# Rework of the second B-projection's value tiles and the residue re-order of the normalised activations, with merged bias-table loads and a longer pause in the differential-attention units

A Trainium2 kernel in Tile, reviewed for correctness before it was run.

## The reference

~~~python
import math
import jax, jax.numpy as jnp
from jax import lax
import numpy as np
D_MODEL = 1024
BATCH = 1
SEQ = 512
DEPTH = 1
HEAD_DIM = 64
DIL_GROUPS = ((128, 1), (512, 4), (2048, 16))
A_HEADS_PER_GROUP = 4
A_HEADS = A_HEADS_PER_GROUP * len(DIL_GROUPS)
A_OUT = A_HEADS_PER_GROUP * HEAD_DIM
B_HEADS = 4
B_V_DIM = 2 * HEAD_DIM
B_OUT = B_HEADS * B_V_DIM
C_HEADS = 4
C_OUT = C_HEADS * HEAD_DIM
IDX_HEADS = 8
IDX_DIM = 64
TOPK_MAX = 256
D_FF = 2816
NUM_BUCKETS = 32
MAX_DISTANCE = 2048
BIAS_HEADS = A_HEADS + B_HEADS + C_HEADS
Q_BLOCK = 128
RMS_EPS = 1e-6
A_QKV_COLS = 3 * A_HEADS * HEAD_DIM
B_QK_COLS = 4 * B_HEADS * HEAD_DIM
B_V_COLS = B_HEADS * B_V_DIM
C_COLS = C_HEADS * HEAD_DIM + 2 * HEAD_DIM
IDX_COLS = IDX_HEADS * IDX_DIM + IDX_DIM + IDX_HEADS
GATE_COLS = 3 * D_MODEL
N_IN = A_QKV_COLS + B_QK_COLS + B_V_COLS + C_COLS + IDX_COLS + GATE_COLS
SPLIT_POINTS = [A_QKV_COLS,
                A_QKV_COLS + B_QK_COLS,
                A_QKV_COLS + B_QK_COLS + B_V_COLS,
                A_QKV_COLS + B_QK_COLS + B_V_COLS + C_COLS,
                A_QKV_COLS + B_QK_COLS + B_V_COLS + C_COLS + IDX_COLS]
kernel_name = "hybrid_gated_dilated_diff_dsa_macaron"
def rms_norm(x, g):
    xf = x.astype(jnp.float32)
    y = xf * lax.rsqrt(jnp.mean(xf * xf, axis=-1, keepdims=True) + RMS_EPS)
    return (y * g.astype(jnp.float32)).astype(x.dtype)
def swiglu(x, w_gate, w_up, w_down):
    return (jax.nn.silu(x @ w_gate) * (x @ w_up)) @ w_down
def rel_bucket(dist):
    n = jnp.maximum(dist, 0)
    max_exact = NUM_BUCKETS // 2
    nf = jnp.maximum(n, 1).astype(jnp.float32)
    large = max_exact + (jnp.log(nf / max_exact) / math.log(MAX_DISTANCE / max_exact)
                         * (NUM_BUCKETS - max_exact)).astype(jnp.int32)
    large = jnp.minimum(large, NUM_BUCKETS - 1)
    return jnp.where(n < max_exact, n, large)
def dilated_window_group(q, k, v, window, dilation, bias_table):
    b, t, h, dh = q.shape
    n = t // dilation
    wn = window // dilation
    nb = -(-n // wn)
    pad = nb * wn - n
    def to_sub(z):
        z = z.reshape(b, n, dilation, h, dh).transpose(0, 2, 1, 3, 4)
        return jnp.pad(z, ((0, 0), (0, 0), (0, pad), (0, 0), (0, 0)))
    qs, ks, vs = to_sub(q), to_sub(k), to_sub(v)
    qb = qs.reshape(b, dilation, nb, wn, h, dh)
    def band(z):
        zp = jnp.pad(z, ((0, 0), (0, 0), (wn, 0), (0, 0), (0, 0))).reshape(b, dilation, nb + 1, wn, h, dh)
        return jnp.concatenate([zp[:, :, :-1], zp[:, :, 1:]], axis=3)
    kb, vb = band(ks), band(vs)
    logits = jnp.einsum('brnqhe,brnkhe->brnhqk', qb, kb).astype(jnp.float32) * (dh ** -0.5)
    a = jnp.arange(wn)[:, None]
    c = jnp.arange(2 * wn)[None, :]
    sub_dist = wn + a - c
    bias = bias_table[rel_bucket(sub_dist * dilation)].astype(jnp.float32)
    logits = logits + bias.transpose(2, 0, 1)
    key_pos = (jnp.arange(nb)[:, None] - 1) * wn + c
    mask = ((sub_dist >= 0) & (sub_dist <= wn))[None] & (key_pos >= 0)[:, None, :]
    logits = jnp.where(mask[:, None], logits, -jnp.inf)
    m = jnp.max(logits, axis=-1)
    p = jnp.exp(logits - m[..., None])
    s = jnp.sum(p, axis=-1)
    o = jnp.einsum('brnhqk,brnkhe->brnqhe', p, vb.astype(jnp.float32))
    def from_sub(z):
        z = z.reshape((b, dilation, nb * wn) + z.shape[4:])[:, :, :n]
        z = jnp.moveaxis(z, 1, 2)
        return z.reshape((b, t) + z.shape[3:])
    return from_sub(o), from_sub(jnp.swapaxes(m, 3, 4)), from_sub(jnp.swapaxes(s, 3, 4))
def dilated_attention(q, k, v, bias_table):
    outs = []
    for g, (w, d) in enumerate(DIL_GROUPS):
        sl = slice(g * A_HEADS_PER_GROUP, (g + 1) * A_HEADS_PER_GROUP)
        outs.append(dilated_window_group(q[:, :, sl], k[:, :, sl], v[:, :, sl], w, d, bias_table[:, sl]))
    m_all = jnp.stack([m for _, m, _ in outs])
    scale = jnp.exp(m_all - jnp.max(m_all, axis=0))
    num = sum(scale[g][..., None] * outs[g][0] for g in range(len(DIL_GROUPS)))
    den = sum(scale[g] * outs[g][2] for g in range(len(DIL_GROUPS)))
    return num / den[..., None]
def diff_attention(qs, ks, v, lam, bias_table):
    t = qs.shape[1]
    dh = qs.shape[-1]
    outs = []
    for start in range(0, t, Q_BLOCK):
        end = start + Q_BLOCK
        logits = jnp.einsum('bqmhe,bkmhe->bmhqk', qs[:, start:end], ks[:, :end]).astype(jnp.float32) * (dh ** -0.5)
        dist = jnp.arange(start, end)[:, None] - jnp.arange(end)[None, :]
        bias = bias_table[rel_bucket(dist)].astype(jnp.float32).transpose(2, 0, 1)
        logits = jnp.where(dist >= 0, logits + bias, -jnp.inf)
        p = jax.nn.softmax(logits, axis=-1)
        w = p[:, 0] - lam * p[:, 1]
        outs.append(jnp.einsum('bhqk,bkhe->bqhe', w, v[:, :end].astype(jnp.float32)))
    return jnp.concatenate(outs, axis=1)
def dsa_attention(q, k, v, q_idx, k_idx, w_idx, bias_table):
    t = q.shape[1]
    dh = q.shape[-1]
    k_sel = min(TOPK_MAX, t // 4)
    gather = jax.vmap(lambda z, i: z[i])
    outs = []
    for start in range(0, t, Q_BLOCK):
        end = start + Q_BLOCK
        n_sel = min(k_sel, end)
        qpos = jnp.arange(start, end)
        raw = jnp.einsum('bqhe,bke->bqhk', q_idx[:, start:end], k_idx[:, :end]).astype(jnp.float32) * (IDX_DIM ** -0.5)
        score = jnp.einsum('bqh,bqhk->bqk', w_idx[:, start:end].astype(jnp.float32) * (IDX_HEADS ** -0.5),
                           jax.nn.relu(raw))
        score = jnp.where(jnp.arange(end)[None, :] <= qpos[:, None], score, -jnp.inf)
        top_val, top_idx = lax.top_k(score, n_sel)
        valid = jnp.isfinite(top_val)
        k_g = gather(k[:, :end], top_idx)
        v_g = gather(v[:, :end], top_idx)
        logits = jnp.einsum('bqhe,bqne->bhqn', q[:, start:end], k_g).astype(jnp.float32) * (dh ** -0.5)
        bias = bias_table[rel_bucket(qpos[None, :, None] - top_idx)].astype(jnp.float32)
        logits = jnp.where(valid[:, None], logits + jnp.moveaxis(bias, 3, 1), -jnp.inf)
        p = jax.nn.softmax(logits, axis=-1)
        outs.append(jnp.einsum('bhqn,bqne->bqhe', p, v_g.astype(jnp.float32)))
    return jnp.concatenate(outs, axis=1)
def token_mixer(h, w_in, qk_gain, diff_lambda, diff_out_norm, w_branch_a, w_branch_b, w_branch_c,
                w_out, rel_bias, layer_idx):
    b, t, _ = h.shape
    proj = h @ w_in
    a_qkv, b_qk, b_v, c_qkv, ix, gates = jnp.split(proj, SPLIT_POINTS, axis=-1)
    a_qkv = a_qkv.reshape(b, t, 3, A_HEADS, HEAD_DIM)
    qa = rms_norm(a_qkv[:, :, 0], qk_gain[0, 0])
    ka = rms_norm(a_qkv[:, :, 1], qk_gain[0, 1])
    o_a = dilated_attention(qa, ka, a_qkv[:, :, 2], rel_bias[:, :A_HEADS])
    o_a = o_a.reshape(b, t, A_OUT).astype(h.dtype)
    b_qk = b_qk.reshape(b, t, 4, B_HEADS, HEAD_DIM)
    qb = rms_norm(b_qk[:, :, 0:2], qk_gain[1, 0])
    kb = rms_norm(b_qk[:, :, 2:4], qk_gain[1, 1])
    lam_init = 0.8 - 0.6 * math.exp(-0.3 * layer_idx)
    lv = diff_lambda.astype(jnp.float32)
    lam = jnp.exp(jnp.sum(lv[0] * lv[1])) - jnp.exp(jnp.sum(lv[2] * lv[3])) + lam_init
    o_b = diff_attention(qb, kb, b_v.reshape(b, t, B_HEADS, B_V_DIM), lam, rel_bias[:, A_HEADS:A_HEADS + B_HEADS])
    o_b = rms_norm(o_b, diff_out_norm) * (1.0 - lam_init)
    o_b = o_b.reshape(b, t, B_OUT).astype(h.dtype)
    qc = rms_norm(c_qkv[..., :C_HEADS * HEAD_DIM].reshape(b, t, C_HEADS, HEAD_DIM), qk_gain[2, 0])
    kc = rms_norm(c_qkv[..., C_HEADS * HEAD_DIM:C_HEADS * HEAD_DIM + HEAD_DIM], qk_gain[2, 1])
    vc = c_qkv[..., C_HEADS * HEAD_DIM + HEAD_DIM:]
    q_idx = ix[..., :IDX_HEADS * IDX_DIM].reshape(b, t, IDX_HEADS, IDX_DIM)
    k_idx = ix[..., IDX_HEADS * IDX_DIM:IDX_HEADS * IDX_DIM + IDX_DIM]
    w_idx = ix[..., IDX_HEADS * IDX_DIM + IDX_DIM:]
    o_c = dsa_attention(qc, kc, vc, q_idx, k_idx, w_idx, rel_bias[:, A_HEADS + B_HEADS:])
    o_c = o_c.reshape(b, t, C_OUT).astype(h.dtype)
    g = jax.nn.sigmoid(gates.reshape(b, t, 3, D_MODEL))
    y = (g[:, :, 0] * (o_a @ w_branch_a) + g[:, :, 1] * (o_b @ w_branch_b)
         + g[:, :, 2] * (o_c @ w_branch_c))
    return y @ w_out
def setup_inputs(seed: int = 0) -> dict:
    key = jax.random.key(seed)
    ks = jax.random.split(key, 20)
    f32 = jnp.float32
    def dense(k, shape, fan_in):
        return jax.random.normal(k, shape, f32) * fan_in ** -0.5
    def gain(k, shape):
        return 1.0 + 0.05 * jax.random.normal(k, shape, f32)
    return {
        "x": jax.random.normal(ks[0], (BATCH, SEQ, D_MODEL), f32),
        "rel_bias": 0.5 * jax.random.normal(ks[1], (NUM_BUCKETS, BIAS_HEADS), f32),
        "ffn1_norm": gain(ks[2], (DEPTH, D_MODEL)),
        "ffn1_w_gate": dense(ks[3], (DEPTH, D_MODEL, D_FF), D_MODEL),
        "ffn1_w_up": dense(ks[4], (DEPTH, D_MODEL, D_FF), D_MODEL),
        "ffn1_w_down": dense(ks[5], (DEPTH, D_FF, D_MODEL), D_FF),
        "mix_norm": gain(ks[6], (DEPTH, D_MODEL)),
        "w_in": dense(ks[7], (DEPTH, D_MODEL, N_IN), D_MODEL),
        "qk_gain": gain(ks[8], (DEPTH, 3, 2, HEAD_DIM)),
        "diff_lambda": 0.1 * jax.random.normal(ks[9], (DEPTH, 4, HEAD_DIM), f32),
        "diff_out_norm": gain(ks[10], (DEPTH, B_V_DIM)),
        "w_branch_a": dense(ks[11], (DEPTH, A_OUT, D_MODEL), A_OUT),
        "w_branch_b": dense(ks[12], (DEPTH, B_OUT, D_MODEL), B_OUT),
        "w_branch_c": dense(ks[13], (DEPTH, C_OUT, D_MODEL), C_OUT),
        "w_out": dense(ks[14], (DEPTH, D_MODEL, D_MODEL), D_MODEL),
        "ffn2_norm": gain(ks[15], (DEPTH, D_MODEL)),
        "ffn2_w_gate": dense(ks[16], (DEPTH, D_MODEL, D_FF), D_MODEL),
        "ffn2_w_up": dense(ks[17], (DEPTH, D_MODEL, D_FF), D_MODEL),
        "ffn2_w_down": dense(ks[18], (DEPTH, D_FF, D_MODEL), D_FF),
    }
def reference(x, rel_bias, ffn1_norm, ffn1_w_gate, ffn1_w_up, ffn1_w_down, mix_norm, w_in, qk_gain,
              diff_lambda, diff_out_norm, w_branch_a, w_branch_b, w_branch_c, w_out,
              ffn2_norm, ffn2_w_gate, ffn2_w_up, ffn2_w_down):
    for i in range(DEPTH):
        x = x + 0.5 * swiglu(rms_norm(x, ffn1_norm[i]), ffn1_w_gate[i], ffn1_w_up[i], ffn1_w_down[i])
        x = x + token_mixer(rms_norm(x, mix_norm[i]), w_in[i], qk_gain[i], diff_lambda[i], diff_out_norm[i],
                            w_branch_a[i], w_branch_b[i], w_branch_c[i], w_out[i], rel_bias, i)
        x = x + 0.5 * swiglu(rms_norm(x, ffn2_norm[i]), ffn2_w_gate[i], ffn2_w_up[i], ffn2_w_down[i])
    return x
_drawn_inputs = setup_inputs
def setup_inputs(seed=0):
    import zlib
    import numpy as np
    out = dict(_drawn_inputs(seed))
    spreads = {}
    factors = {'diff_lambda': 6.548, 'ffn2_norm': 3.155}
    for name, (base, spread) in spreads.items():
        noise = np.random.default_rng([zlib.crc32(name.encode()), seed]).standard_normal(out[name].shape)
        drawn = base * np.exp(spread * noise) if base else spread * noise
        out[name] = __import__('jax').numpy.asarray(drawn.astype(out[name].dtype))
    for name, factor in factors.items():
        out[name] = (out[name] * factor).astype(out[name].dtype)
    return out
~~~

## The kernel before

This version passed the check below.

Parts that the change does not touch are left out, as marked.

~~~python
import math
from contextlib import ExitStack
import numpy as np
import concourse.bass as bass
import concourse.tile as tile
from concourse import mybir
from concourse._compat import with_exitstack
from concourse.masks import make_identity
F32 = mybir.dt.float32
F32R = mybir.dt.float32r
AF = mybir.ActivationFunctionType
ALU = mybir.AluOpType
AX = mybir.AxisListType
PSUM = bass.MemoryType.PSUM
DRAM = bass.MemoryType.DRAM
SEQ, DM, HD = 512, 1024, 64
NT = SEQ // 128
KD = DM // 128
NBUCK, MAXDIST, NHEADS = 32, 2048, 20
EPS = 1e-6
NEG = -1.0e30
TAKEN = -3.0e38
TOPK = min(256, SEQ // 4)
A_Q, A_K, A_V = 0, 768, 1536
B_Q, B_K, B_V = 2304, 2816, 3328
C_Q, IDX_Q, IDX_K, GATES = 3840, 4224, 4736, 4808
C_W = 456
LAM_INIT = 0.8 - 0.6 * math.exp(-0.3 * 0)
TABW = 1024 + 256
# ... lines 30 to 48 left out
ROOM = {"p": 6, "ph": 3, "t4": 19}
class Weights:
# ... lines 51 to 62 left out
    def load(self, s):
        while self.n_load <= min(s, len(self.specs) - 1):
            raw = self.raw_pool.tile([128, 2048], F32, tag="raw", name=f"raw{self.n_load}")
# ... lines 66 to 69 left out
    def split(self, last):
        nc = self.nc
        while self.n_split <= min(last, len(self.order) - 1):
# ... lines 73 to 85 left out
            else:
                hi = self.pool.tile([128, 1024], F32R, tag="whi", name=f"whi{i}")
                lo = self.pool.tile([128, 1024], F32R, tag="wlo", name=f"wlo{i}")
# ... lines 89 to 96 left out
            elif p == len(self.specs[s][1]) - 1:
                self.load(s + self.ahead_load)
    def get(self, name, p):
        i = self.first[name, p]
        self.split(i)
# ... lines 102 to 146 left out
class Lanes:
# ... lines 148 to 173 left out
    def run(self, main):
        n = len(self.cur)
        for cost in main:
            self.now += cost
            for k in range(n):
                i = (self.turn + k) % n
                if self.step(i):
                    self.turn = i + 1
                    break
    def until(self, done):
        while not done():
            self.now += 0.3
# ... lines 186 to 194 left out
def hybrid_trunk_kernel(ctx: ExitStack, tc: tile.TileContext, x, rel_bias, ffn1_norm, ffn1_w_gate, ffn1_w_up,
# ... lines 196 to 202 left out
    const = ctx.enter_context(tc.tile_pool(name="const", bufs=1))
    rawp = ctx.enter_context(tc.tile_pool(name="rawp", bufs=2))
    wsp = ctx.enter_context(tc.tile_pool(name="wsp", bufs=4))
    big = ctx.enter_context(tc.tile_pool(name="big", bufs=19))
    big2 = ctx.enter_context(tc.tile_pool(name="big2", bufs=6))
    tmp = ctx.enter_context(tc.tile_pool(name="tmp", bufs=2))
    small = ctx.enter_context(tc.tile_pool(name="small", bufs=8))
    psum = ctx.enter_context(tc.tile_pool(name="psum", bufs=1, space=PSUM))
    dram = ctx.enter_context(tc.tile_pool(name="dram", bufs=1, space=DRAM))
    ctx.enter_context(tc.manual_schedule())
    def mm(name):
        return psum.tile([128, 512], F32, tag="mm", name=name, bufs=3)
    def sc(name):
        return psum.tile([128, 512], F32, tag="sc", name=name, bufs=3)
    def tr(name):
        return psum.tile([128, 512], F32, tag="tr", name=name, bufs=2)
    def t4(name, dt=F32):
        return big.tile([128, 1024], dt, tag="t4", name=name)
# ... lines 221 to 224 left out
    def stat(name, n):
        w = 8 if n == 5 else n
        return small.tile([128, w], F32, tag=f"st{w}", name=name, bufs=12 if w == 4 else 8)[:, :n]
    specs, plan, blocks = [], [], {}
    def add_spec(loads, parts, name, planned=True):
        specs.append((loads, parts, name))
        if planned:
            plan.extend((name, p) for p in range(len(parts)))
    def cols(w, name, c0, planned=True):
        def view(raw):
            return raw.rearrange("p (k c) -> p k c", k=8)
# ... lines 236 to 248 left out
    def ffn_specs(f):
        wg, wu, wd = ffn_w[f]
        for c in range(4):
            src = wd[c * 512:c * 512 + 512].rearrange("(k p) c -> p k c", p=128)
            blocks[f"w{f}{c}"] = Blocks(
                nc, lambda h, c=c: big2.tile([128, 4, 512], F32, tag="hT", name=f"raww{f}{c}{h}"),
# ... lines 255 to 317 left out
    W = Weights(nc, rawp, wsp, specs, plan, blocks, 2)
# ... lines 319 to 323 left out
    HALVES = slice(0, 512), slice(512, 1024)
    def load_gain(i, g, eng):
        b = t4(f"gain{i}")
        eng.dma_start(b, bass.AP(tensor=g.tensor, offset=g.offset, ap=[[0, 128], [1, DM]]))
        gain_b[i] = [b[:, h] for h in HALVES]
    gain_row = t4("gain_row")[0:1, :]
# ... lines 330 to 336 left out
    ones = tmp.tile([128, 128], F32, tag="cm", name="ones", bufs=1)[0:1, :]
    nc.gpsimd.memset(ones, 1.0)
    ident = const.tile([128, 128], F32, name="ident")
    make_identity(nc, ident)
    warm = sc("warm")
    def warm_up(n):
        for _ in range(n):
            nc.tensor.matmul(warm[:, :128], ident, ident, start=True, stop=True)
    warm_up(3)
    gain_b[0] = []
    for h in HALVES:
        gain_b[0].append((sc if h.start else mm)(f"gain0{h.start}"))
        nc.tensor.matmul(gain_b[0][-1], ones, gain_row[:, h], start=True, stop=True)
    warm_up(2)
    neghalf = const.tile([128, 8], F32, name="neghalf")
    nc.gpsimd.memset(neghalf, -0.5)
    flip = const.tile([128, 128], F32, name="flip")
    nc.gpsimd.memset(flip, 0.0)
    nc.gpsimd.affine_select(out=flip, in_=flip, pattern=[[1, 128]], compare_op=ALU.not_equal, fill=1.0,
                            base=-127, channel_multiplier=1)
    qkg = const.tile([128, 6], F32, name="qkg")
    dng = const.tile([128, 1], F32, name="dng")
    neglam = const.tile([128, 1], F32, name="neglam")
    tab = dram.tile([NHEADS, TABW], F32, name="tab")
    x1d = dram.tile([SEQ, DM], F32, name="x1d")
    g0d = dram.tile([SEQ, 264], F32, name="g0d")
    def setup_loads():
        t = {}
        g_src = qk_gain[0].rearrange("m j e -> e (m j)")
        for s in range(2):
            nc.gpsimd.dma_start(qkg[s * 64:(s + 1) * 64, :], g_src)
        nc.gpsimd.dma_start(dng, diff_out_norm[0].rearrange("(p o) -> p o", o=1))
        t["lv"] = t4("lv")
        nc.gpsimd.dma_start(t["lv"][:, :256].rearrange("p (a e) -> p a e", a=4),
                            bass.AP(tensor=diff_lambda.tensor, offset=diff_lambda.offset,
                                    ap=[[0, 128], [64, 4], [1, 64]]))
        st = t4("tabs")
        t["rb"], t["oh"] = st[:NBUCK, 0:NHEADS], st[:NBUCK, 64:704]
        t["tm"] = tmp.tile([128, TABW], F32, tag="work", name="tabm", bufs=1)[:NHEADS]
        nc.gpsimd.dma_start(t["rb"], rel_bias)
        nc.gpsimd.dma_start(t["oh"], onehot)
        nc.gpsimd.dma_start(t["tm"], tabmask)
        return t
    def setup_work(t):
# ... lines 381 to 383 left out
        lv = t["lv"][:, :256].rearrange("p (a e) -> p a e", a=4)
        pr = t["lv"][:, 256:384].rearrange("p (a e) -> p a e", a=2)
        d2, e2 = stat("lamd", 2), stat("lame", 2)
        for i in range(2):
            nc.vector.tensor_tensor(pr[:, i, :], lv[:, 2 * i, :], lv[:, 2 * i + 1, :], op=ALU.mult)
        nc.vector.tensor_reduce(d2, pr, axis=AX.X, op=ALU.add)
        nc.scalar.activation(e2, d2, AF.Exp)
        nc.vector.tensor_tensor(neglam, e2[:, 1:2], e2[:, 0:1], op=ALU.subtract)
        nc.vector.tensor_scalar(neglam, neglam, -LAM_INIT, None, op0=ALU.add)
        p0, p1, tm = tr("tab0"), tr("tab1"), t["tm"]
        nc.tensor.matmul(p0[:NHEADS, :], t["rb"], t["oh"][:, 0:512], start=True, stop=True)
        nc.tensor.matmul(p1[:NHEADS, :128], t["rb"], t["oh"][:, 512:640], start=True, stop=True)
        nc.vector.tensor_tensor(tm[:, 0:512], p0[:NHEADS, :], tm[:, 0:512], op=ALU.add)
        nc.vector.tensor_tensor(tm[:, 1024:1152], p1[:NHEADS, :128], tm[:, 1024:1152], op=ALU.add)
        nc.gpsimd.dma_start(tab, tm)
    def bias_tile(name, h0, nh, start, n):
        b = t4(name)
        v = b[:, :nh * n].rearrange("p (h n) -> p h n", h=nh)
        for h in range(nh):
            src = bass.AP(tensor=tab.tensor, offset=tab.offset + (h0 + h) * TABW + start, ap=[[1, 128], [1, n]])
            nc.scalar.dma_start(v[:, h, :], src)
        return v
    def mm3(ps, terms):
        n = len(terms)
        for i, (lh, ll, rh, rl) in enumerate(terms):
            for q, (l, r) in enumerate(((lh, rh), (lh, rl), (ll, rh))):
                nc.tensor.matmul(ps, l, r, start=i == 0 and q == 0, stop=i == n - 1 and q == 2)
                if q == 2 or ps.shape[1] == 512:
                    yield ps.shape[1] * (1 if ps.shape[1] == 512 else 3) / 2400
    def split(hi, lo, src):
        nc.scalar.activation(hi, src, AF.Copy)
        nc.vector.tensor_tensor(lo, src, hi.bitcast(F32), op=ALU.subtract)
    def rstd_of(ss, n, width, name):
        v = stat(name + "v", width)
        nc.vector.tensor_scalar(v, ss, 1.0 / n, EPS, op0=ALU.mult, op1=ALU.add)
        r = stat(name + "r", width)
        nc.gpsimd.tensor_tensor(r, v, neghalf[:, :width], op=ALU.pow)
        return r
    def new_hT(name):
        return [tuple(big2.tile([128, 4, 512], F32R, tag="hT", name=f"{name}{x}{k}") for x in "hl") for k in range(2)]
    def norm_1(t, gi):
        sq = tmp.tile([128, 1280], F32, tag="work", name=f"sq{gi}{t}", bufs=1)[:, :DM]
        ss = stat(f"ss{gi}{t}", 1)
        nc.scalar.activation(sq, xt[t], AF.Square, accum_out=ss)
        rstds[gi, t] = rstd_of(ss, DM, 1, f"nr{gi}{t}")
# ... lines 429 to 433 left out
    def norm_3(t, hT, gi, qs=(0, 1)):
        h = hs[gi, t]
        for q in qs:
            pv = tr(f"nt{gi}{t}{q}").rearrange("p (k c) -> p k c", k=4)
            for k in range(4):
                nc.tensor.transpose(pv[:, k, :], h[:, (4 * q + k) * 128:(4 * q + k + 1) * 128], ident)
            hh, hl = hT[q]
            split(hh[:, :, tok(t)], hl[:, :, tok(t)], pv)
    def hk(hT, k, s):
        return hT[k // 4][0][:, k % 4, s], hT[k // 4][1][:, k % 4, s]
    ALL = slice(0, SEQ)
    def tok(t):
        return slice(t * 128, (t + 1) * 128)
    def by_residue(rows):
        return rows.rearrange("(c r) f -> r c f", r=4)
    def to_residues(dst, i):
        return dst.rearrange("p k (r c) -> p k c r", r=4)[:, :, 32 * i:32 * i + 32, :]
    def ffn(f, hT, order, hooks, after_tile):
        aT = {}
        def mm_in(kind, p, j, ps, s):
            wh, wl = W.get(f"{kind}{f}{p}", j)
            for k, _ in enumerate(mm3(ps[:, s], [(wh[:, k, :], wl[:, k, :]) + hk(hT, k, s) for k in range(KD)])):
                if p == 10 and kind == "u" and k % 12 == 0 or p and k == 0:
                    W.bg(4 if p == 10 else 2)
        def act_g(ff, g):
            th = tmp.tile([128, 512], F32, tag="z", name=f"th{f}{ff}")
            nc.scalar.activation(th, g, AF.Tanh, scale=0.5)
            m = tmp.tile([128, 512], F32, tag="bm", name=f"m{f}{ff}")
            nc.vector.scalar_tensor_tensor(m, th, 1.0, g, op0=ALU.add, op1=ALU.mult)
            return m
        def act_u(ff, m, u):
            a = tmp.tile([128, 512], F32, tag="p", name=f"a{f}{ff}", bufs=6)
# ... lines 466 to 473 left out
            split(aT[ff][0], aT[ff][1], a)
        T1, T2 = slice(0, 256), slice(256, 512)
        firsts, late = {}, []
        def left_blocks(ff, a):
            c, pr = ff // 4, ff // 2 % 2
            plus = lambda out, l, r, op=ALU.add: nc.gpsimd.tensor_tensor(out, l, r, op=op)
            if ff % 2 == 0:
                if pr == 0:
# ... lines 482 to 506 left out
        INTO = ((0, 1, 1), (1, 1, 1)), ((1, 0, 1), (1, 1, -1)), ((0, 0, -1), (0, 1, 1)), ((0, 0, 1), (1, 1, 1)),             ((1, 1, 1),), ((0, 0, 1), (1, 0, 1)), ((0, 0, 1),)
# ... lines 508 to 529 left out
        for p in range(11):
# ... lines 531 to 566 left out
            if p in hooks:
                hooks[p]()
        parts = [W.get(f"d{f}5_{k // 2}", k % 2) for k in range(4)]
        for t in range(NT):
            down_tile(t, 18, parts, nstage.tick)
# ... lines 572 to 575 left out
    hT = new_hT("ha")
    W.sub = nc.gpsimd
    norm_1(0, 0)
    norm_2(0, 0)
# ... lines 580 to 591 left out
    def u_part(f, p):
        return lambda: W.split(W.first[f"u{f}0", p])
    lo2, hi2 = slice(0, 256), slice(256, 512)
    rest = [("u", 1, lo2), ("g", 0, hi2), ("g", 1, hi2), ("u", 0, hi2), ("u", 1, hi2)]
    order = [n0(1, 2), n0(0, 3), ("g", 0, lo2), n0(2, 2), n0(1, 3), u_part(0, 0), ("g", 1, lo2), n0(2, 3), u_part(0, 1),
# ... lines 597 to 600 left out
    def hook2():
        setup_work(setup["t"])
    hm = []
    def after1(t):
        def one():
            norm_1(t, 1)
            nc.scalar.dma_start(x1d[t * 128:(t + 1) * 128, :], xt[t])
        def three():
            if not hm:
                hm.extend(new_hT("hm"))
            norm_3(t, hm, 1)
        nstage.push(one, lambda: norm_2(t, 1), three)
    ffn(0, hT, order, {0: hook0, 1: hook2, 8: lambda: load_gain(1, mix_norm, nc.gpsimd)}, after1)
    def head_norm(ps, nh, name, then, swap):
        w = {}
        def one():
            sq = tmp.tile([128, 256], F32, tag="sq", name=name + "sq")
            nc.scalar.activation(sq[:, :nh * HD], ps, AF.Square)
            ss = stat(name + "ss", nh)
            nc.vector.tensor_reduce(ss, sq[:, :nh * HD].rearrange("p (h e) -> p h e", h=nh), axis=AX.X, op=ALU.add)
            w["r"] = rstd_of(ss, HD, nh, name)
        def two():
            qn = w["q"] = tmp.tile([128, 256], F32, tag="qn", name=name + "qn", bufs=4)
            dst = qn.rearrange("p (h m e) -> p m h e" if swap else "p (m h e) -> p m h e", h=2, m=2)
            nc.vector.tensor_tensor(dst, ps.rearrange("p (m h e) -> p m h e", h=2, m=2),
                                    w["r"].rearrange("p (m h) -> p m h", m=2).unsqueeze(3).to_broadcast([128, 2, 2, HD]),
                                    op=ALU.mult)
        pst.push(one, two, lambda: then(w["q"]))
    pst = Stages()
    def heads_T(qn, dst, t, g, name, perm):
        pv = tr(name)[:, :256].rearrange("p (a c) -> p a c", a=2)
        for a in range(2):
            nc.tensor.transpose(pv[:, a, :], qn[:, a * 128:(a + 1) * 128], perm)
        nc.scalar.activation(dst[:, :, tok(t)], pv, AF.Copy, scale=g)
    def proj_tile(parts, n, t, name):
        ps = mm(name)[:, :n]
        terms = []
        for k in range(KD):
            lh, ll = hk(hm, k, tok(t))
            w = parts[k // 4]
            terms.append((lh, ll, w[0][:, k % 4, :], w[1][:, k % 4, :]))
        yield from mm3(ps, terms)
        return ps
    C = {}
    state = {}
    def proj_c():
        C["q"] = t4p("cq")
        kk = t4p("ck")
        C["k"], C["ik"] = kk[:, 0, :], kk[:, 1, :]
        C["v"] = tmp.tile([128, NT, HD], F32, tag="cv", name="cv", bufs=1)
        C["w"] = tmp.tile([128, NT, 8], F32, tag="cw", name="cw", bufs=1)
        wn = tmp.tile([128, NT, 8], F32, tag="ast1", name="wn", bufs=1)
        def tick():
            nstage.tick()
            pst.tick()
            W.bg()
        def c_tile(t):
            ps = mm(f"c{t}")[:, :C_W]
            yield from mm3(ps, [hk(hm, k, tok(t)) + (parts[k // 2][0][:, k % 2, :], parts[k // 2][1][:, k % 2, :])
                                for k in range(KD)])
            w = {}
            def one():
                sq = tmp.tile([128, 512], F32, tag="bm", name=f"csq{t}")[:, :320]
# ... lines 664 to 669 left out
            def two():
                qn = w["q"] = tmp.tile([128, 512], F32, tag="z", name=f"cqn{t}")
# ... lines 672 to 677 left out
            def three():
                pv = tr(f"ct{t}").rearrange("p (a c) -> p a c", a=4)
                for a in range(4):
                    nc.tensor.transpose(pv[:, a, :], w["q"][:, a * 128:(a + 1) * 128], flip if a < 2 else ident)
                nc.scalar.activation(C["q"][:, :, tok(t)], pv[:, 0:2, :], AF.Copy, scale=qkg[:, 4:5])
                nc.scalar.activation(C["k"][:, tok(t)], pv[:, 2, :], AF.Copy, scale=qkg[:, 5:6])
                nc.scalar.activation(C["ik"][:, tok(t)], pv[:, 3, :], AF.Copy)
            pst.push(one, two, three)
            tick()
        parts = [W.get(f"c{p // 2}", p % 2) for p in range(4)]
        for t in range(NT):
            if t == 3:
# ... lines 690 to 692 left out
        for j in range(2):
            dst = t4p(f"iq{j}")
            C["iq"] += [dst[:, 0, :], dst[:, 1, :]]
            parts = [W.get(f"iq{j}", p) for p in range(2)]
            for t in range(NT):
                ps = yield from proj_tile(parts, 256, t, f"iq{j}{t}")
                qn = tmp.tile([128, 256], F32, tag="qn", name=f"iqs{j}{t}", bufs=4)
                nc.vector.tensor_copy(qn, ps)
# ... lines 701 to 704 left out
            if j == 0:
                pw = tr("wflip")
                nc.tensor.matmul(pw[:, :8 * NT], flip, wn.rearrange("p t h -> p (t h)"), start=True, stop=True)
                nc.vector.tensor_copy(C["w"].rearrange("p t h -> p (t h)"), pw[:, :8 * NT])
    def proj_qkv(nq, nk, nv, gq, gk, dst, name, swap=False):
        if name == "a2":
            qk, vo = (big2.tile([128, 2, 1024], F32, tag="hT", name=f"a2{x}") for x in ("qk", "vo"))
            dst["q"], dst["k"] = (qk[:, i].rearrange("p (k t) -> p k t", k=2) for i in range(2))
            dst["v"], AO[2] = (vo[:, i].rearrange("p (t c) -> p t c", t=NT) for i in range(2))
            AO[2, "st"] = tmp.tile([128, NT, 8], F32, tag="ast2", name="ast2", bufs=1)
        else:
            dst["q"] = t4p(name + "q")
            dst["k"] = t4p(name + "k")
            dst["v"] = t4(name + "v").rearrange("p (t c) -> p t c", t=NT)
        for which, wname, g in (("q", nq, gq), ("k", nk, gk)):
            parts = [W.get(wname, p) for p in range(2)]
            for t in range(NT):
                ps = yield from proj_tile(parts, 256, t, f"{name}{which}{t}")
                head_norm(ps, 4, f"{name}{which}n{t}",
                          lambda qn, which=which, t=t, g=g: heads_T(qn, dst[which], t, g, f"{name}{which}t{t}",
                                                                    flip if which == "q" else ident), swap)
                pst.tick()
                if t < 2:
                    W.bg()
        parts = [W.get(nv, p) for p in range(2)]
        for t in range(NT):
            ps = yield from proj_tile(parts, 256, t, f"{name}v{t}")
            nc.scalar.activation(dst["v"][:, t, :], ps, AF.Copy)
            pst.tick()
            if t < 2:
                W.bg()
    live = {"p": 0, "ph": 0, "t4": 6}
    def take(what, n):
        while live[what] + n > ROOM[what]:
            yield 0.3
        live[what] += n
    banks = [0.0] * 3
    def take_banks(n, time):
        while sorted(banks)[n - 1] > L.now:
            yield 0.2
        banks.sort()
        banks[:n] = [L.now + time] * n
    def need(n):
        L.until(lambda: live["t4"] + n <= ROOM["t4"])
        live["t4"] += n
    def probs(jobs, name):
        ps, zs, ps_out = {}, [], []
        used, off = {}, 512
        for j, (qT, kT, half, qs, ks, n, bias, s, neg) in enumerate(jobs):
            if half not in ps:
                ps[half], used[half] = sc(f"{name}{half}"), 0
            cut = slice(used[half], used[half] + n)
            used[half] += n
            hs = slice(64 * half, 64 * half + 64)
            nc.tensor.matmul(ps[half][:, cut], qT[hs, qs], kT[hs, ks], start=True, stop=True)
            zs.append(ps[half][:, cut])
        for j, (src, job) in enumerate(zip(zs, jobs)):
            n = job[5]
            if off + n > 512:
                z = tmp.tile([128, 512], F32, tag="z", name=f"{name}z{j}")
                p = tmp.tile([128, 512], F32, tag="p", name=f"{name}p{j}", bufs=6)
                off = 0
            c = slice(off, off + n)
            off += n
            nc.vector.tensor_tensor_reduce(z[:, c], src, job[6], op0=ALU.add, op1=ALU.min, scale=-1.0,
                                           scalar=3.0e38, accum_out=job[8])
            zs[j] = z[:, c]
            ps_out.append(p[:, c])
        for z, p, job in zip(zs, ps_out, jobs):
            nc.scalar.activation(p, z, AF.Exp, bias=job[8], scale=-1.0, accum_out=job[7])
        return ps_out
    def pv(items, evac, name):
# ... lines 777 to 779 left out
        for p, v in items:
            for i in range(len(v)):
                nc.tensor.transpose(ptv[:, k, :], p[:, i * 128:(i + 1) * 128], ident)
                k += 1
        ph = tmp.tile([128, 512], F32, tag="ph", name=name + "ph", bufs=3).rearrange("p (k c) -> p k c", k=4)
# ... lines 785 to 789 left out
        for j, (p, v) in enumerate(items):
            for i in range(len(v)):
                nc.tensor.matmul(o[:, j * dv:(j + 1) * dv], ph[:, k, :], v[i], start=i == 0, stop=i == len(v) - 1)
                k += 1
        live["ph"] -= 1
        evac(o[:, :len(items) * dv])
    def o_T(on, dst, t, g, name):
        pvw = tr(name)[:, :256].rearrange("p (a c) -> p a c", a=2)
        for a in range(2):
            nc.tensor.transpose(pvw[:, a, :], on[:, a * 128:(a + 1) * 128], flip)
        if g is None:
            split(dst[0][:, :, tok(t)], dst[1][:, :, tok(t)], pvw)
            return
        src = pvw.rearrange("p a (c r) -> p a c r", r=4)
        hi, lo = to_residues(dst[0], t), to_residues(dst[1], t)
        nc.scalar.activation(hi, src, AF.Copy, scale=g)
        if isinstance(g, float):
            nc.vector.tensor_tensor(lo, src, hi.bitcast(F32), op=ALU.subtract)
            return
        for a in range(2):
            nc.vector.scalar_tensor_tensor(lo[:, a], src[:, a], g, hi[:, a].bitcast(F32), op0=ALU.mult, op1=ALU.subtract)
    BO, biasB = {}, {}
    def unit_b(hf, B, i):
        if hf not in BO:
# ... lines 814 to 817 left out
            yield 3.0
        while BO[hf] is None:
            yield 0.3
        n = 128 * (i + 1)
        bias = biasB[hf][:, :, 384 - 128 * i:512]
        on = tmp.tile([128, 256], F32, tag="on", name=f"bon{hf}{i}", bufs=6)
        heads = [[0, 1]] if i == 0 else [[0], [1]]
        for hs in heads:
            nmn = f"b{hf}{i}{hs[0]}"
            nh, np = len(hs), 1 if i < 2 else 2
            s, neg = stat(nmn + "s", 4), stat(nmn + "m", 4)
            jobs = [(B["q"][:, h, :], B["k"][:, h, :], m, tok(i), slice(0, n), n, bias[:, h, :],
                     s[:, nh * m + a:nh * m + a + 1], neg[:, nh * m + a:nh * m + a + 1])
                    for a, h in enumerate(hs) for m in range(2)]
            yield from take("p", np)
            yield from take_banks(2, 1.0 + np)
            p = probs(jobs, nmn)
            yield 1.5 + np
            rs, cf = stat(nmn + "r", 4), stat(nmn + "c", 2)
            nc.vector.reciprocal(rs[:, :2 * nh], s[:, :2 * nh])
            nc.vector.tensor_tensor(cf[:, :nh], s[:, :nh], rs[:, nh:2 * nh], op=ALU.mult)
            nc.vector.tensor_scalar(cf[:, :nh], cf[:, :nh], neglam, None, op0=ALU.mult)
            for a in range(nh):
                nc.vector.scalar_tensor_tensor(p[2 * a], p[2 * a + 1], cf[:, a:a + 1], p[2 * a], op0=ALU.mult, op1=ALU.add)
            yield 1.5
            items = [(p[2 * a], [B["v"][:, k, 128 * h:128 * h + 128] for k in range(i + 1)]) for a, h in enumerate(hs)]
            def evac(o):
                for a, h in enumerate(hs):
                    nc.scalar.activation(on[:, 128 * h:128 * h + 128], o[:, 128 * a:128 * a + 128], AF.Copy,
                                         scale=rs[:, a:a + 1])
            yield from pv(items, evac, nmn)
            live["p"] -= np
            yield 0.5
        onv = on.rearrange("p (h e) -> p h e", h=2)
        sq = tmp.tile([128, 256], F32, tag="sq", name=f"bsq{hf}{i}")
        nc.scalar.activation(sq, on, AF.Square)
        ss = stat(f"bss{hf}{i}", 2)
        nc.vector.tensor_reduce(ss, sq.rearrange("p (h e) -> p h e", h=2), axis=AX.X, op=ALU.add)
        r = rstd_of(ss, 128, 2, f"bn{hf}{i}")
        yield 2.0
        nc.vector.tensor_tensor(onv, onv, r.unsqueeze(2).to_broadcast([128, 2, 128]), op=ALU.mult)
        yield 2.0
        o_T(on, BO[hf], i, dng, f"bot{hf}{i}")
        state["b"] = state.get("b", 0) + 1
        state[hf] = state.get(hf, 0) + 1
        if state[hf] == NT:
            live["t4"] -= 4
    work = {}
    def idx_setup():
        wk = tmp.tile([128, 1280], F32, tag="work", name="work", bufs=1)
# ... lines 868 to 871 left out
        cm = tmp.tile([128, 128], F32, tag="cm", name="cm", bufs=1)
        nc.gpsimd.memset(cm, 0.0)
        nc.gpsimd.affine_select(out=cm, in_=cm, pattern=[[-1, 128]], compare_op=ALU.is_ge, fill=NEG,
                                base=127, channel_multiplier=-1)
        for i in range(1, NT):
            nc.gpsimd.memset(work[i][:, :128 * i], 0.0)
            nc.gpsimd.tensor_copy(work[i][:, 128 * i:], cm)
    def idx_scores(i):
        n = 128 * (i + 1)
        w = work[i]
        for h0 in range(0, 8, 2):
            yield from take_banks(2, 2.0)
            ps = [sc(f"ix{i}{h0 + a}")[:, :n] for a in range(2)]
            for a in range(2):
                hs = slice(64 * a, 64 * a + 64)
                nc.tensor.matmul(ps[a], C["iq"][h0 // 2][hs, tok(i)], C["ik"][hs, :n], start=True, stop=True)
            for a in range(2):
                rl = tmp.tile([128, 512], F32, tag="z", name=f"rl{i}{h0 + a}")[:, :n]
                nc.scalar.activation(rl, ps[a], AF.Relu)
                nc.vector.scalar_tensor_tensor(w, rl, C["w"][:, i, h0 + a:h0 + a + 1], w, op0=ALU.mult, op1=ALU.add)
            yield 1.6
    def topk(i):
# ... lines 894 to 900 left out
    CO = {}
    biasC = []
    def unit_c(i):
# ... lines 904 to 909 left out
        on = tmp.tile([128, 256], F32, tag="on", name=f"con{i}", bufs=6)
        per, np = (4, 2, 2, 2)[i], (1, 1, 2, 2)[i]
        for h0 in range(0, 4, per):
            nmn = f"c{i}{h0}"
            hs = slice(h0, h0 + per)
            b = biasC[h0 // 2][:, :, 384 - 128 * i:512]
            yield from take("p", np)
            yield from take_banks(2, 1.5 + np)
            if i == 1:
                bm = tmp.tile([128, 512], F32, tag="bm", name=nmn + "bm").rearrange("p (h n) -> p h n", h=2)
                nc.vector.tensor_tensor(bm, b, work[i].unsqueeze(1).to_broadcast([128, 2, n]), op=ALU.add)
                bs = [bm[:, a, :] for a in range(per)]
            elif i:
                bs = []
                for a in range(2):
                    bs.append(tmp.tile([128, 512], F32, tag="bm", name=f"{nmn}bm{a}")[:, :n])
# ... lines 926 to 931 left out
            nc.vector.reciprocal(rs[:, hs], s[:, hs])
            def evac(o, c=slice(h0, h0 + per)):
                nh = c.stop - c.start
                if nh == 1:
# ... lines 936 to 957 left out
    def unit_a(g, A, t):
# ... lines 959 to 969 left out
        if g and g not in AO:
            AO[g] = None
            yield from take("t4", 1)
            AO[g, "st"] = tmp.tile([128, NT, 8], F32, tag=f"ast{g}", name=f"ast{g}", bufs=1)
# ... lines 974 to 978 left out
        if g == 0:
            pk = tmp.tile([128, 264], F32, tag="on", name=f"pk{t}", bufs=6)
# ... lines 981 to 1007 left out
    def merge_a(dst, r):
# ... lines 1009 to 1016 left out
        p0 = tmp.tile([128, 264], F32, tag="on", name=f"p0{r}", bufs=6)
# ... lines 1018 to 1038 left out
        on = tmp.tile([128, 256], F32, tag="on", name=f"aon{r}", bufs=6)
        o2 = tmp.tile([128, 256], F32, tag="qn", name=f"ao2{r}", bufs=4)
# ... lines 1041 to 1065 left out
    def gates(b, nk, oT, done, yh=None):
        per = 8 if nk == 2 else 4
        first = not ys
        def tanh(ps, j):
# ... lines 1070 to 1072 left out
            th = ys[j // 2][:, j % 2, :] if first else tmp.tile([128, 512], F32, tag="z", name=f"gth{b}{j}")
# ... lines 1074 to 1080 left out
        for j in range(8):
# ... lines 1082 to 1084 left out
            elif not last:
                ps = yield from gate_mm(b, j, 1 if j % per else 3)
                if first:
                    ps = tanh(ps, j)
            if j % per == 0:
                bp = [W.get(f"br{b}_{j // per}", p) for p in range(2)]
            br = mm(f"br{b}{j}")
            cs = slice(128 * (j % 4), 128 * (j % 4) + 128)
            terms = []
            for k in range(nk):
                w = bp[j // 4 if nk == 2 else k // 2]
                terms.append((w[0][:, k % 2, cs], w[1][:, k % 2, cs]) + oT(k))
            for k, cost in enumerate(mm3(br, terms)):
                if j < 2 and k % 3 == 2:
                    W.bg(2)
                yield cost
            if last:
                ps = yield from gate_mm(b, j, 3)
                if first:
                    ps = tanh(ps, j)
                if yh is not None:
                    W.bg(4)
            th = ps if first else tanh(ps, j)
            y = ys[j // 2][:, j % 2, :]
            if first:
                nc.vector.scalar_tensor_tensor(y, th, 1.0, br, op0=ALU.add, op1=ALU.mult)
                continue
            a = tmp.tile([128, 512], F32, tag="bm", name=f"ga{b}{j}")
            nc.vector.scalar_tensor_tensor(a, th, 1.0, br, op0=ALU.add, op1=ALU.mult)
            nc.vector.tensor_tensor(y, y, a, op=ALU.add)
            if yh is None:
                continue
            if j % 2 == 0:
                yh.append((t4k(f"yh{j}"), t4k(f"yl{j}")))
            split(yh[-1][0][:, j % 2, :], yh[-1][1][:, j % 2, :], y)
    def oT_of(pairs):
# ... lines 1121 to 1123 left out
    L = Lanes(4)
# ... lines 1125 to 1135 left out
    def proj_b(hf):
        need(3)
        L.run(proj_qkv(f"bq{hf}", f"bk{hf}", f"bv{hf}", qkg[:, 2:3], qkg[:, 3:4], Bs[hf], f"b{hf}", True))
        for i in (3, 2, 1, 0):
            L.add(3.05, unit_b(hf, Bs[hf], i))
    def proj_a(g):
        if g < 2:
            need(3)
        L.run(proj_qkv(f"aq{g}", f"ak{g}", f"av{g}", qkg[:, 0:1], qkg[:, 1:2], As[g], f"a{g}"))
        for t in range(NT):
            L.add(3 + 0.1 * g, unit_a(g, As[g], t))
    L.add(6, unit_c(0))
    W.sub = nc.gpsimd
    rm = []
    def new_rm(q):
        return tuple(big2.tile([128, 4, 512], F32R, tag="hT", name=f"rm{x}{q}") for x in "hl")
    def re_order(copy, dst, src, ks):
        copy(dst[:, ks, :].rearrange("p k (r c) -> p k r c", r=4),
             src[:, ks, :].rearrange("p k (c r) -> p k r c", r=4))
    def early_rm():
        rm.append(new_rm(0))
        for x in range(2):
            for h in range(2):
                re_order(nc.vector.tensor_copy, rm[0][x], hm[0][x], slice(2 * h, 2 * h + 2))
                yield 6.0
    proj_a(0)
    proj_b(0)
    L.add(0, early_rm())
    proj_b(1)
    L.until(lambda: len(rm) > 0)
    rm.append(new_rm(1))
    for x in range(2):
        for ks, copy in ((slice(0, 2), nc.vector.tensor_copy), (slice(2, 4), (nc.scalar.copy, nc.gpsimd.tensor_copy)[x])):
            re_order(copy, rm[1][x], hm[1][x], ks)
    hm[:] = rm
    proj_a(1)
    proj_a(2)
    W.sub = nc.vector
    L.scale = 1.3
    L.run(gates(1, 4, oT_of([BO[0], BO[1]]), lambda: state.get("b", 0) == 8))
    L.scale = 1.4
    L.run(gates(0, 2, oT_of([oa]), lambda: state.get("m", 0) == 4))
    yh = []
    L.run(gates(2, 2, lambda k: oT_of([CO[0]])(k), lambda: state.get("c", 0) == 4, yh))
    load_gain(2, ffn2_norm, nc.gpsimd)
    xt[:] = [t4(f"x1_{t}") for t in range(NT)]
    for t in range(NT):
        nc.gpsimd.dma_start(xt[t], by_residue(x1d)[t])
    hT2 = []
    def wo_tile(t, ns, parts, hook=None):
        for half in range(2):
            csl = slice(512 * half, 512 * half + 512)
            ps = (mm, sc)[half](f"wo{ns[0]}{t}{half}")
            terms = []
            for i, n in enumerate(ns):
                for k in range(2):
                    w = parts[2 * i + k]
                    terms.append((yh[n][0][:, k, tok(t)], yh[n][1][:, k, tok(t)], w[0][:, 0, csl], w[1][:, 0, csl]))
            drain(mm3(ps, terms))
            if half == 0 and hook is not None:
                hook()
            nc.vector.scalar_tensor_tensor(xt[t][:, csl], ps, 0.5, xt[t][:, csl], op0=ALU.mult, op1=ALU.add)
    for n in range(2):
        parts = [W.get(f"wo{n}", p) for p in range(2)]
        for t in range(NT):
            W.bg(4 if n else 2)
            wo_tile(t, (n,), parts)
    parts = [W.get(f"wo{2 + k // 2}", k % 2) for k in range(4)]
    def after_wo(t):
        def three():
# ... lines 1206 to 1219 left out
_INS = ["x", "rel_bias", "ffn1_norm", "ffn1_w_gate", "ffn1_w_up", "ffn1_w_down", "mix_norm", "w_in", "qk_gain",
        "diff_lambda", "diff_out_norm", "w_branch_a", "w_branch_b", "w_branch_c", "w_out", "ffn2_norm",
        "ffn2_w_gate", "ffn2_w_up", "ffn2_w_down"]
def kernel(**inputs):
# ... lines 1224 to 1228 left out
    for name, a in [(n, inputs[n]) for n in _INS] + [("onehot", onehot), ("tabmask", tabmask)]:
        a = np.ascontiguousarray(a)
        arrays[f"in_{name}"] = a
        args.append(nc.dram_tensor(f"in_{name}", a.shape, mybir.dt.from_np(a.dtype), kind="ExternalInput").ap())
    args.append(nc.dram_tensor("out_x", (1, SEQ, DM), F32, kind="ExternalOutput").ap())
# ... lines 1234 to 1238 left out
~~~

## The change

The kernel re-orders the mixer's normalised activations by token residue before the dilated groups 1 and 2, and the second half of that copy had to wait until the whole of `proj_b(1)` was emitted. The change runs the last two value tiles of `b1` as two accumulations side by side, first over k 0–3 and then over k 4–7. The slots of `hm[0]` therefore come free early, and the copy of `hm[1]` overlaps the remaining matmuls. Each bias tile is now loaded with one DMA in place of one per head, and the larger differential-attention units wait a little longer before their transposes.

~~~diff
--- before.py
+++ after.py
@@ -398,17 +398,17 @@
         nc.gpsimd.dma_start(tab, tm)
     def bias_tile(name, h0, nh, start, n):
         b = t4(name)
         v = b[:, :nh * n].rearrange("p (h n) -> p h n", h=nh)
-        for h in range(nh):
-            src = bass.AP(tensor=tab.tensor, offset=tab.offset + (h0 + h) * TABW + start, ap=[[1, 128], [1, n]])
-            nc.scalar.dma_start(v[:, h, :], src)
+        nc.scalar.dma_start(v, bass.AP(tensor=tab.tensor, offset=tab.offset + h0 * TABW + start,
+                                       ap=[[1, 128], [TABW, nh], [1, n]]))
         return v
-    def mm3(ps, terms):
+    def mm3(ps, terms, first=True, last=True):
         n = len(terms)
         for i, (lh, ll, rh, rl) in enumerate(terms):
             for q, (l, r) in enumerate(((lh, rh), (lh, rl), (ll, rh))):
-                nc.tensor.matmul(ps, l, r, start=i == 0 and q == 0, stop=i == n - 1 and q == 2)
+                nc.tensor.matmul(ps, l, r, start=first and i == 0 and q == 0,
+                                 stop=last and i == n - 1 and q == 2)
                 if q == 2 or ps.shape[1] == 512:
                     yield ps.shape[1] * (1 if ps.shape[1] == 512 else 3) / 2400
     def split(hi, lo, src):
         nc.scalar.activation(hi, src, AF.Copy)
@@ -631,16 +631,13 @@
         pv = tr(name)[:, :256].rearrange("p (a c) -> p a c", a=2)
         for a in range(2):
             nc.tensor.transpose(pv[:, a, :], qn[:, a * 128:(a + 1) * 128], perm)
         nc.scalar.activation(dst[:, :, tok(t)], pv, AF.Copy, scale=g)
+    def proj_terms(parts, t, ks):
+        return [hk(hm, k, tok(t)) + (parts[k // 4][0][:, k % 4, :], parts[k // 4][1][:, k % 4, :]) for k in ks]
     def proj_tile(parts, n, t, name):
         ps = mm(name)[:, :n]
-        terms = []
-        for k in range(KD):
-            lh, ll = hk(hm, k, tok(t))
-            w = parts[k // 4]
-            terms.append((lh, ll, w[0][:, k % 4, :], w[1][:, k % 4, :]))
-        yield from mm3(ps, terms)
+        yield from mm3(ps, proj_terms(parts, t, range(KD)))
         return ps
     C = {}
     state = {}
     def proj_c():
@@ -726,10 +723,20 @@
                 pst.tick()
                 if t < 2:
                     W.bg()
         parts = [W.get(nv, p) for p in range(2)]
+        early = {}
         for t in range(NT):
-            ps = yield from proj_tile(parts, 256, t, f"{name}v{t}")
+            if name == "b1" and t == 2:
+                early = {u: mm(f"{name}v{u}")[:, :256] for u in (2, 3)}
+                for ks in (range(4), range(4, 8)):
+                    if ks[0]:
+                        late_rm()
+                    for u in (2, 3):
+                        yield from mm3(early[u], proj_terms(parts, u, ks), ks[0] == 0, ks[0] > 0)
+            ps = early.get(t)
+            if ps is None:
+                ps = yield from proj_tile(parts, 256, t, f"{name}v{t}")
             nc.scalar.activation(dst["v"][:, t, :], ps, AF.Copy)
             pst.tick()
             if t < 2:
                 W.bg()
@@ -838,9 +845,9 @@
             nc.vector.tensor_tensor(cf[:, :nh], s[:, :nh], rs[:, nh:2 * nh], op=ALU.mult)
             nc.vector.tensor_scalar(cf[:, :nh], cf[:, :nh], neglam, None, op0=ALU.mult)
             for a in range(nh):
                 nc.vector.scalar_tensor_tensor(p[2 * a], p[2 * a + 1], cf[:, a:a + 1], p[2 * a], op0=ALU.mult, op1=ALU.add)
-            yield 1.5
+            yield 1.5 if np == 1 else 2.6
             items = [(p[2 * a], [B["v"][:, k, 128 * h:128 * h + 128] for k in range(i + 1)]) for a, h in enumerate(hs)]
             def evac(o):
                 for a, h in enumerate(hs):
                     nc.scalar.activation(on[:, 128 * h:128 * h + 128], o[:, 128 * a:128 * a + 128], AF.Copy,
@@ -1157,17 +1164,20 @@
         for x in range(2):
             for h in range(2):
                 re_order(nc.vector.tensor_copy, rm[0][x], hm[0][x], slice(2 * h, 2 * h + 2))
                 yield 6.0
+        state["rm"] = True
+    def late_rm():
+        L.until(lambda: state.get("rm"))
+        rm.append(new_rm(1))
+        for x in range(2):
+            for ks, copy in ((slice(0, 2), nc.vector.tensor_copy),
+                             (slice(2, 4), (nc.scalar.copy, nc.gpsimd.tensor_copy)[x])):
+                re_order(copy, rm[1][x], hm[1][x], ks)
     proj_a(0)
     proj_b(0)
     L.add(0, early_rm())
     proj_b(1)
-    L.until(lambda: len(rm) > 0)
-    rm.append(new_rm(1))
-    for x in range(2):
-        for ks, copy in ((slice(0, 2), nc.vector.tensor_copy), (slice(2, 4), (nc.scalar.copy, nc.gpsimd.tensor_copy)[x])):
-            re_order(copy, rm[1][x], hm[1][x], ks)
     hm[:] = rm
     proj_a(1)
     proj_a(2)
     W.sub = nc.vector
~~~

## The check

The check is the build for the chip, then a run in the instruction-level simulator with its race detector on. The run must end, and the outputs must be finite and agree with the reference within bounds. The ways it can end:

A. it passes
B. a data race: two accesses to the same memory (SBUF, PSUM or DRAM) that nothing orders, a PSUM bank conflict among them
C. a semaphore race: a wait that different increments can meet, or an increment or clear that is not ordered with a wait and can change what the wait sees
D. deadlock or hang: instructions wait on each other for ever, whether the build finds the cycle, the simulator stops, or the run times out
E. NaN or inf turns up in an output or on the way
F. wrong values: finite, but they differ from the reference by more than the check allows
G. a read of memory that was never written or still holds another tile's data, or an access out of bounds
H. the build refuses the kernel: no space, an operand or instruction that the hardware rules do not allow, or a check of the builder such as low-precision accumulation
I. the chip stops the program with an error

## The review, before the run

**Slots of tag `hT` (`big2`, bufs=6), the place that deserves the least trust.**
- When `late_rm` runs, four `hm` tiles and the two tiles of `rm[0]` are live, so all six slots are held. `new_rm(1)` needs two, and only `hm[0]` can give them.
- If anything later in program order still touched `hm[0]`, the build could find a deadlock.
- The readers of `hm[0]` are the matmuls with k 0–3 and `early_rm`. The q and k passes and value tiles 0 and 1 of `b1` are already emitted. The first pass, `range(4)`, covers u = 2 and u = 3 before `if ks[0]: late_rm()`.
- `early_rm` is finished, because `L.until(lambda: state.get("rm"))` waits for a flag set after its fourth copy. The old test, `len(rm) > 0`, was weaker.
- The second pass uses k 4–7, and `hk` takes `hT[k // 4]`, so it reads only `hm[1]`. No lane unit shown reads `hm`.
- `a2qk` and `a2vo` later take the slots of `hm[1]`, giving 4 + 2 = 6 as before.

**Values read in the second pass.** `hm[:] = rm` still comes after `proj_b(1)`, so the k 4–7 terms see unpermuted tokens, matching the k 0–3 terms. The copies only read `hm[1]`, so they do not conflict with the matmuls reading it.

**PSUM accumulation.**
- `early` holds two `mm` tiles, each [128, 512] fp32, which is one 2 KiB bank each.
- The Trainium skill's PSUM page says a start clears the written bits over the whole bank in the quadrants written, so two open groups that both use a start and write the same quadrants are safe only in different banks. Here they are.
- The flags are `first = ks[0] == 0` and `last = ks[0] > 0`. Each bank gets one start at k=0, q=0 and one stop at k=7, q=2, over 24 matmuls.

**Slots of tag `mm` (bufs=3).**
- `early` holds two across the yields and across `L.until`.
- The last k tile's `head_norm` stages have had three ticks by t = 2 (k3, v0, v1). Even if a push starts one tick late, stage `two` has released that bank.
- The q and k passes already keep two `mm` tiles open across yields, with one waiting for `two` and one accumulating. If a lane's `pv` output uses `mm`, it is written and evacuated within one step, so three suffice.

**Trace-time control flow.**
- `late_rm` calls `L.until` from the main generator, not from a lane, so no running generator is re-entered.
- `early_rm` needs only lane time once started, and the earlier version also relied on lanes reaching it. Nothing main does between t = 2 and the end of `b1` frees a lane resource.
- `late_rm` is a closure defined before `proj_b(1)` runs. The name test matches `f"b{hf}"` for hf = 1 only.
- `early.get(t)` gives None for t = 0 and 1, and an AP for t = 2 and 3.

**Engine waits.** The Vector, Scalar and GpSimd copies into `rm[1]` wait for PE matmuls emitted earlier, so every wait points backwards in program order. Tile generates the semaphores.

**Bias DMA.**
- The source `[[1, 128], [TABW, nh], [1, n]]` from `h0 * TABW + start` names the same addresses as the old loop, with the same upper bound. The destination is `[128, nh, n]` in the same order.
- The source repeats elements but the destination does not. The Trainium skill's DMA page allows a repeated source.
- With nh = 2 there are 256 runs over 16 engines, far from any descriptor limit. `setup_loads` already uses a source of this shape.

**Lane timing.** `yield 1.5 if np == 1 else 2.6` changes interleaving only. `p`, `ph` and `t4` are counted by `take` and `need`. `z` and `sq` in `unit_b` are consumed within one step. A `unit_b` lane holds about one `st4` tile across a yield against 12 slots, and one `on` tile against 6.

**Numerics and weights.** Term order within a group is unchanged (k ascending, three products each). `parts` stays live to the last matmul, and no `W.bg` call falls inside the split.

Chances: A 89%, B 1%, C 1%, D 5%, E 0.5%, F 1.5%, G 1%, H 0.8%, I 0.2%.

Forecast: A.

## The result

The version passed the check. It also gave the right result on a Trainium2 chip.

## Which parts matter

Each of these was run through the same check:

- the change without its part at lines 410 to 410 (from `nc.tensor.matmul(ps, l, r, start=i == 0 and q == 0, stop=i == n - 1 an`) of the kernel before: gave wrong values ("output 0 (1, 512, 1024): relative error 7.732e-02 (under 2e-2 is asked for); farthest at (0, 406, 225): -5.399377346038818 for -2.8385660648345947")

## Why

**Accumulation across the split.** `mm3` is now called twice on the same PSUM tile, once with `range(4)` and once with `range(4, 8)`.
- `start=first and i == 0 and q == 0` puts the only start at k=0. `stop=last and i == n - 1 and q == 2` puts the only stop at k=7. Each tile thus gets 24 matmuls in one group.
- The run with this part left out decides it. With the old flags the result was wrong, with a relative error of 7.732e-02 where under 2e-2 is asked for.
- By the code, the second call then started a new group and overwrote the k 0–3 sum. Value tiles 2 and 3 of `b1`, tokens 256–511, kept only half their contraction. The farthest element, at token 406, lies in that range.
- All other callers use the defaults `first=True, last=True` and keep the old flags.

**Two groups open at once.** `early = {u: mm(...)[:, :256] for u in (2, 3)}` takes two `mm` tiles of [128, 512] fp32, one 2 KiB bank each. The Trainium skill's page "PSUM — Partial Sum Buffer" says a start clears the written bits of the whole bank in the quadrants it writes. Both groups fit in one bank's 512 columns, but there the start for u=3 would make the next matmul of u=2 overwrite its partial sum. Not run.

**Slots of `hT` (six).** Four `hm` tiles and two `rm[0]` tiles fill them, so `rm[1]` must take those of `hm[0]`.
- The outer loop is over `ks` and the inner over `u`. All matmuls on `hm[0]` therefore precede `late_rm()`, and the second pass reads only `hT[1]` through `hk`.
- With the loops exchanged, u=3 would still need `hm[0]` after `rm[1]` asked for its slots. That invites a slot deadlock. Not run.
- `late_rm` waits for `state.get("rm")`, set after the fourth copy of `early_rm`. The old test `len(rm) > 0` holds as soon as the tiles are appended, while copies from `hm[0]` may still be to come. Keeping it at the earlier call point would have been a risk. Not run.

**Which activations are read.** `hm[:] = rm` still follows `proj_b(1)`, so both passes use tokens in original order. Moved into `late_rm`, it would have mixed two token orders in one sum. Not run.

**Bank count.** Three `mm` banks have to serve the two open groups and any tile not yet released. The stages of the last `head_norm` tile had ticks after k3, v0 and v1 before `early` is made. `Stages` is among the lines left out; the pass shows that three banks suffice.

**Bias load.** `ap=[[1, 128], [TABW, nh], [1, n]]` from `h0 * TABW + start` covers the addresses of the old per-head loop, in the order of `v`.

The evidence does not settle what the `state["rm"]` test, the merged DMA or `yield 1.5 if np == 1 else 2.6` each contribute, since none was run apart. Nor does it show any time gained.

## On a chip

The version also gave the right result on a Trainium2 chip, so the values are not left open for that run. Nothing shown gives its time there, or says how other inputs or repeated runs behave.

## The review in hindsight

The forecast was right. Two steps carried it: the order of the passes against the six `hT` slots, and the line "Each bank gets one start at k=0, q=0 and one stop at k=7, q=2, over 24 matmuls." The run with the old flags confirms that the values depend on the second point. The review also saw that the new flag is stronger than `len(rm) > 0`.

It gave the least trust to the slots, which no run tested apart, while the part shown to be necessary was the flags. It checked both.

One sentence is loose: "No lane unit shown reads `hm`." `early_rm` is added with `L.add(0, early_rm())` and reads `hm[0]`. The review lists it as a reader a few lines earlier, so the conclusion stands.

## What to carry to other kernels

When one accumulation is cut into several calls of a helper, check that start falls only on the first matmul of the whole sum. A start on each call drops the earlier partial sums, and here that showed only as wrong values. If several such groups are open at once, each with its own start and writing the same quadrants, check that each has its own PSUM bank, because a start clears the written bits of the whole bank in its quadrants.
